# A change to a kernel

A Trainium2 kernel in Tile. Each change is traced through the code before it is run; then its result is given, and at the end why.

## The inputs

From the reference program:

~~~python
D_MODEL = 1024
BATCH = 1
SEQ = 256
DEPTH = 2
GLA_HEADS = 4
GLA_VW = D_MODEL // 2
GLA_DV = GLA_VW // GLA_HEADS
GLA_KW = GLA_VW // 2
GLA_DK = GLA_KW // GLA_HEADS
GLA_LORA = 16
GLA_TAU = 16.0
GLA_CHUNK = 64
RWKV_W = D_MODEL - GLA_VW
RWKV_HEAD = 64
RWKV_HEADS = RWKV_W // RWKV_HEAD
RWKV_W_LORA = 32
RWKV_A_LORA = 32
RWKV_G_LORA = 96
RWKV_LNX_EPS = 64e-5
ATT_HEADS = 8
ATT_HEAD = D_MODEL // ATT_HEADS
IDX_HEADS = 8
IDX_DIM = 64
TOPK_MAX = 256
Q_BLOCK = 128
ROPE_THETA = 10000.0
NEG = -1e30
PEER_HEADS = 8
PEER_DKEY = 128
PEER_NKEYS = 128
PEER_N_EXPERTS = PEER_NKEYS * PEER_NKEYS
PEER_TOPK = 16
PEER_TOKEN_BLOCK = 128
DN_ALPHA = (2 * DEPTH) ** 0.25
DN_BETA = (8 * DEPTH) ** -0.25
LN_EPS = 1e-5
N_EVEN = (DEPTH + 1) // 2
N_ODD = DEPTH // 2
GLA_SPLITS = (GLA_KW, GLA_KW, GLA_VW, GLA_VW, GLA_LORA)
RWKV_SPLITS = (RWKV_W, RWKV_W, RWKV_W, RWKV_W_LORA, RWKV_A_LORA, RWKV_G_LORA)
GLA_IN = sum(GLA_SPLITS)
RWKV_IN = sum(RWKV_SPLITS)
F32 = jnp.float32
def setup_inputs(seed: int = 0) -> dict:
    key = jax.random.key(seed)
    ks = iter(jax.random.split(key, 32))
    def nrm(shape, scale):
        return jax.random.normal(next(ks), shape, F32) * scale
    E, O, L, D = N_EVEN, N_ODD, DEPTH, D_MODEL
    return {
        'x': nrm((BATCH, SEQ, D), 1.0),
        'even_w_in': nrm((E, D, EVEN_IN), D ** -0.5),
        'gla_a_w2': nrm((E, GLA_LORA, GLA_KW), GLA_LORA ** -0.5),
        'gla_a_b': nrm((E, GLA_KW), 0.1),
        'gla_norm_g': 1.0 + nrm((E, GLA_DV), 0.05),
        'rwkv_mu': jax.random.uniform(next(ks), (E, RWKV_IN), F32, 0.0, 1.0),
        'rwkv_w0': jax.random.uniform(next(ks), (E, RWKV_W), F32, -6.5, -1.5),
        'rwkv_w2': nrm((E, RWKV_W_LORA, RWKV_W), 0.1 * RWKV_W_LORA ** -0.5),
        'rwkv_a0': nrm((E, RWKV_W), 0.1),
        'rwkv_a2': nrm((E, RWKV_A_LORA, RWKV_W), 0.5 * RWKV_A_LORA ** -0.5),
        'rwkv_g2': nrm((E, RWKV_G_LORA, RWKV_W), 2.0 * RWKV_G_LORA ** -0.5),
        'rwkv_k_k': 0.85 + nrm((E, RWKV_W), 0.05),
        'rwkv_k_a': 1.0 + nrm((E, RWKV_W), 0.05),
        'rwkv_r_k': nrm((E, RWKV_HEADS, RWKV_HEAD), 0.1),
        'rwkv_lnx_g': 1.0 + nrm((E, RWKV_W), 0.05),
        'rwkv_lnx_b': nrm((E, RWKV_W), 0.02),
        'even_w_out': nrm((E, D, D), DN_BETA * D ** -0.5),
        'odd_w_in': nrm((O, D, ODD_IN), D ** -0.5),
        'odd_w_out': nrm((O, D, D), DN_BETA * D ** -0.5),
        'mix_ln_g': 1.0 + nrm((L, D), 0.05),
        'mix_ln_b': nrm((L, D), 0.02),
        'peer_w_q': nrm((L, D, PEER_HEADS * PEER_DKEY), D ** -0.5),
        'peer_sub_keys': nrm((L, PEER_HEADS, 2, PEER_NKEYS, PEER_DKEY // 2), (PEER_DKEY // 2) ** -0.5),
        'peer_u': nrm((L, PEER_N_EXPERTS, D), D ** -0.5),
        'peer_v': nrm((L, PEER_N_EXPERTS, D), DN_BETA * PEER_HEADS ** -0.5),
        'ffn_ln_g': 1.0 + nrm((L, D), 0.05),
        'ffn_ln_b': nrm((L, D), 0.02),
    }
def setup_inputs(seed=0):
    import zlib
    import numpy as np
    out = dict(_drawn_inputs(seed))
    spreads = {}
    factors = {'gla_a_b': 4.795,
     'gla_norm_g': 4.148,
     'rwkv_w2': 8.0,
     'rwkv_a0': 3.375,
     'rwkv_k_k': 3.316,
     'rwkv_k_a': 2.895,
     'rwkv_lnx_g': 3.068,
     'rwkv_lnx_b': 5.055}
    for name, (base, spread) in spreads.items():
        noise = np.random.default_rng([zlib.crc32(name.encode()), seed]).standard_normal(out[name].shape)
        drawn = base * np.exp(spread * noise) if base else spread * noise
        out[name] = __import__('jax').numpy.asarray(drawn.astype(out[name].dtype))
    for name, factor in factors.items():
        out[name] = (out[name] * factor).astype(out[name].dtype)
    return out
~~~

## The kernel

This version passes the check below. Parts that the changes do not touch are left out, as marked.

~~~python
import math
from contextlib import ExitStack
import numpy as np
import concourse.bass as bass
import concourse.tile as tile
from concourse import mybir
from concourse._compat import with_exitstack
F32 = mybir.dt.float32
F32R = mybir.dt.float32r
U32 = mybir.dt.uint32
BF16 = mybir.dt.bfloat16
AF = mybir.ActivationFunctionType
OP = mybir.AluOpType
AX = mybir.AxisListType
PSUM = bass.MemoryType.PSUM
P = 128
T = 256
# ... lines 18 to 21 left out
KAPPA = math.exp(-0.5)
# ... lines 23 to 27 left out
NC = sum(na * nb for _, na, nb in CAND)
RATE = 1.35
PC = {}
def _cols():
    n = 0
    for name, w in (("w0", 4), ("a0", 4), ("kk", 4), ("ka", 4), ("rk", 4), ("lg", 4), ("lb", 4), ("mu", 14),
                    ("ab", 2), ("gn", 1)):
        PC[name] = n
# ... lines 36 to 41 stand in the diff
    def __init__(self, ctx, tc, a, stop):
        self.tc, self.nc, self.a, self.stop = tc, tc.nc, a, stop
# ... lines 44 to 50 stand in the diff
        self.w_ps = pool("wps", 4, space=PSUM)
        self.qi = 0
    def dma(self):
        return self.nc.sync
    def load_raw(self, src, n=2048):
        t = self.raw.tile([P, 2048], F32, name="raw")
        self.dma().dma_start(t[:, :n], src)
        return t
    def pair_t(self, w, i):
        n = w.shape[-1]
# ... lines 61 to 66 left out
        h = self.hl.tile([P, 1024], F32R, name="wh")
# ... lines 68 to 71 left out
    def tiles(self, src, n):
        for i in range(n):
            if i % 2 == 0:
                raw = self.load_raw(src(i // 2))
            yield self.split(raw, i % 2)
    def proj(self, out, h, l, xh, xl):
        mm = self.nc.tensor.matmul
# ... lines 79 to 83 left out
    def accum(self, acc, ch, cl, vh, vl, first, last):
        mm = self.nc.tensor.matmul
        for tb in range(2):
            c = slice(tb * P, (tb + 1) * P)
            for n, (x, y) in enumerate(((ch, vh), (ch, vl), (cl, vh))):
                for dh in range(2):
                    mm(acc[tb * 2 + dh], x[:, c], y[:, dh * 512:(dh + 1) * 512],
                       start=first and n == 0, stop=last and n == 2)
    def wps(self):
        return self.w_ps.tile([P, 512], F32, name="wps")
    def accs(self):
        return [self.acc_ps.tile([P, 512], F32, name="acc") for _ in range(4)]
# ... lines 96 to 99 left out
        self.ident = c[:, 0:P]
        self.iota = c[:, P:2 * P]
        self.ones = c[:, 2 * P:3 * P]
        self.iota16 = self.const.tile([P, 16, 16], BF16, name="iota16")
        nc.gpsimd.tensor_copy(self.iota16, c[:, 3 * P:3 * P + 16].unsqueeze(2).to_broadcast([P, 16, 16]))
        e = self.const.tile([P, 2], F32, name="eps")
        nc.vector.memset(e[:, 0:1], LN_EPS)
        nc.vector.memset(e[:, 1:2], LNX_EPS)
        self.eps = e
# ... lines 109 to 111 left out
    def transpose_x(self):
        nc = self.nc
        xh = self.xp.tile([P, 8, T], F32R, name="xh")
        xl = self.xp.tile([P, 8, T], F32R, name="xl")
        for tb in range(2):
            for g in range(2):
# ... lines 118 to 122 left out
                pv = p.rearrange("p (k t) -> p k t", k=4)
                nc.scalar.copy(xh[o], pv)
                nc.vector.tensor_sub(xl[o], pv, xh[o].bitcast(F32))
        self.xh, self.xl = xh, xl
    def layer_norm(self, acc, row):
        nc = self.nc
        gb = self.load_raw(ap(self.a["ln"], row * 2048, [[0, P], [1, 2048]]))
        for tb in range(2):
# ... lines 131 to 133 left out
            for dh in range(2):
                s = slice(dh * 512, (dh + 1) * 512)
                nc.vector.scalar_tensor_tensor(x[:, s], x[:, s], SQ2, acc[tb * 2 + dh], op0=OP.mult, op1=OP.add)
                nc.vector.bn_stats(st[:, dh * 6:dh * 6 + 6], x[:, s])
            nc.vector.bn_aggr(ag[:, 0:2], st)
            nc.scalar.activation(ag[:, 2:3], ag[:, 1:2], AF.Sqrt, bias=self.eps[:, 0:1], scale=1.0)
            nc.vector.reciprocal(ag[:, 3:4], ag[:, 2:3])
            nc.vector.tensor_scalar(x, x, ag[:, 0:1], ag[:, 3:4], op0=OP.subtract, op1=OP.mult)
            nc.vector.tensor_mul(x, x, gb[:, :1024])
            nc.vector.tensor_add(x, x, gb[:, 1024:])
    def out_proj(self, w, ct_h, ct_l):
        acc = self.accs()
        for k, (h, l) in enumerate(self.tiles(lambda i: self.pair_n(w, i), 8)):
            self.accum(acc, ct_h[:, k], ct_l[:, k], h, l, k == 0, k == 7)
        return acc
    def peer(self, layer):
        nc, a = self.nc, self.a
        V = nc.vector
        with ExitStack() as ctx:
            cp = ctx.enter_context(self.tc.tile_pool(name="cbuf", bufs=1))
            pk = ctx.enter_context(self.tc.tile_pool(name="pk", bufs=1))
# ... lines 155 to 186 left out
            for i, (h, l) in enumerate(self.tiles(lambda i: self.pair_t(u, i), P)):
# ... lines 188 to 190 left out
                if i % 2:
                    m = state["m"]
                    pv = p.rearrange("p (i t) -> p i t", i=2)
# ... lines 194 to 196 left out
                    if m:
                        tmp = pk.tile([P, 2, T], F32, name="ge")
# ... lines 199 to 210 left out
            acc = self.accs()
# ... lines 212 to 222 left out
        V = nc.vector
        p = self.acc_ps.tile([P, 512], F32, name="acc")
# ... lines 225 to 238 left out
    def route(self, tb, qT, sk, scratch, picks):
        nc = self.nc
        V = nc.vector
# ... lines 242 to 268 left out
        for a0, na, nb in CAND:
# ... lines 270 to 286 left out
        fl = u()
        V.tensor_copy(fl, pos)
        V.tensor_scalar(q, pos, 8, None, op0=OP.bitwise_and)
        V.tensor_add(q, q, pos)
        V.tensor_scalar(m, pos, 32, None, op0=OP.is_ge)
        V.copy_predicated(fl, m, q)
        q, m = u(), u()
        V.tensor_scalar(q, pos, 12, None, op0=OP.bitwise_and)
        V.tensor_scalar(q, q, 3, 16, op0=OP.mult, op1=OP.add)
        V.tensor_add(q, q, pos)
        V.tensor_scalar(m, pos, 48, None, op0=OP.is_ge)
        V.copy_predicated(fl, m, q)
        q, m = u(), u()
        V.tensor_scalar(q, pos, 16, 896, op0=OP.mult, op1=OP.subtract)
        V.tensor_scalar(m, pos, 64, None, op0=OP.is_ge)
# ... lines 302 to 322 left out
        V.tensor_sub(gt, best, best[:, :, 0:1].to_broadcast([P, 8, 16]))
        nc.scalar.activation(gt, gt, AF.Exp)
        sm = scratch(16)
        V.tensor_reduce(sm[:, 0:8], gt, axis=AX.X, op=OP.add)
        V.reciprocal(sm[:, 8:16], sm[:, 0:8])
        V.tensor_mul(gt, gt, sm[:, 8:16].unsqueeze(2).to_broadcast([P, 8, 16]))
        p = self.wps()
        for c in range(3):
# ... lines 331 to 486 stand in the diff
                for hh in range(2):
                    h = slice(hh * 64, hh * 64 + 64)
                    n = 2 * j + hh
                    art = ar[h, q].rearrange("p a t -> p (a t)")
# ... lines 491 to 518 stand in the diff
                        if lvl < 6:
                            mm(p[:, n * P:(n + 1) * P], Tt[c][:, n4 + n], x[:, n], start=True, stop=True)
                        mm(q[:, n * P:(n + 1) * P], x[:, n], Tt[c][:, n4 + n], start=True, stop=True)
                    if lvl < 6:
# ... lines 523 to 535 stand in the diff
                    mm(p[:, j * P:(j + 1) * P], ar[:, 2 * j + c, 0], S0[:, j], start=j == 0, stop=False,
# ... lines 537 to 598 stand in the diff
        V.scalar_tensor_tensor(fl(z), fl(z), 0.0, fl(e), op0=OP.min, op1=OP.subtract)
        b = mp.tile([P, 2, 4, 64], F32, name="b")
        bf = b.rearrange("p j n t -> p (j n t)")
        for j in range(2):
            V.tensor_tensor_scan(b[:, j].rearrange("p n t -> p (n t)"), self.reset[:, 0:T], z[:, j], 0.0,
                                 op0=OP.mult, op1=OP.add)
# ... lines 605 to 608 left out
        S.activation(fl(e), bf, AF.Exp, scale=1.0 / 16)
        V.scalar_tensor_tensor(fl(qi), fl(gq), 0.125, fl(e), op0=OP.mult, op1=OP.mult)
        S.activation(fl(ki), bf, AF.Exp, scale=-1.0 / 16)
        V.tensor_mul(fl(ki), fl(ki), fl(gk))
        ko = mp.tile([P, 2, T], F32, name="ko", tag="e")
        bl = b[:, :, :, 63]
        S.activation(dec, bl, AF.Exp, scale=1.0 / 16)
        for j in range(2):
# ... lines 617 to 623 stand in the diff
                nc.tensor.transpose(p[:, c * T + j * P:c * T + (j + 1) * P], ko[:, j, c * P:(c + 1) * P], self.ident)
        S.copy(fl(koT), p)
        AT = mp.tile([P, 8, P], F32, name="AT")
        nc.gpsimd.memset(AT, 0.0)
        for c in range(2):
            for hh in range(2):
                p = self.wps()
                h = slice(hh * 64, hh * 64 + 64)
# ... lines 632 to 637 left out
        for n in range(3):
            t = slice((n % 2) * 64, (n % 2) * 64 + 64)
            for j in range(2):
                p = self.wps()
                for hh in range(2):
                    h, hd = slice(hh * 64, hh * 64 + 64), 2 * j + hh
                    mm(p[h, :P], koT[t, n // 2, hd * 64:(hd + 1) * 64], gvT[t, n // 2, hd * P:(hd + 1) * P],
                       start=True, stop=True)
                if n == 0:
                    S.copy(St[:, j, 0], p[:, :P])
                else:
                    V.scalar_tensor_tensor(St[:, j, n], St[:, j, n - 1], dec[:, j, n:n + 1], p[:, :P], op0=OP.mult,
                                           op1=OP.add)
        o = mp.tile([P, 4, T], F32, name="o")
        sq = mp.tile([P, 4, T], F32, name="osq", tag="AT")
        for hd in range(4):
            j, hh = divmod(hd, 2)
            h = slice(hh * 64, hh * 64 + 64)
            p = self.wps()
            for c in range(2):
                mm(p[:, c * P:(c + 1) * P], gvT[:, c, hd * P:(hd + 1) * P], AT[:, c * 4 + hd], start=c == 0,
                   stop=False, skip_group_check=True)
            for n in range(1, 4):
                mm(p[:, n * 64:(n + 1) * 64], St[h, j, n - 1], qi[h, j, n * 64:(n + 1) * 64], start=False,
                   stop=n == 3, skip_group_check=True)
# ... lines 663 to 680 stand in the diff
        nc, a = self.nc, self.a
        V, S, mm = nc.vector, nc.scalar, nc.tensor.matmul
        scale = 128 ** -0.5
        with ExitStack() as ctx:
            mp = ctx.enter_context(self.tc.tile_pool(name="ds", bufs=1))
            tmp = ctx.enter_context(self.tc.tile_pool(name="dst", bufs=2))
# ... lines 687 to 690 left out
            cs = {64: (dc[:, o:o + T], dc[:, o + T:o + 2 * T]), 32: (dc[:, o + 2 * T:o + 3 * T], dc[:, o + 3 * T:o + 4 * T])}
            causal = [dc[:, o + 4 * T:o + 5 * T].bitcast(U32), dc[:, o + 5 * T:o + 6 * T].bitcast(U32)]
# ... lines 693 to 700 left out
            src = lambda i: ap(a["win1"], i * P * 2048, [[2048, P], [1, 2048]])
            dest = [None, (ki, 32)] + [(qi[:, j], 32) for j in range(4)] + [(k, 64), None] + \
# ... lines 703 to 735 left out
            cth = self.xp.tile([P, 8, T], F32R, name="xh")
            ctl = self.xp.tile([P, 8, T], F32R, name="xl")
            for tb in range(2):
                W = (tb + 1) * P
# ... lines 740 to 742 left out
                for h in range(0, 8, 2):
                    p = self.wps()
                    pv = p.rearrange("p (h s) -> p h s", h=2)[:, :, :W]
# ... lines 746 to 755 left out
                for h in range(8):
                    V.tensor_scalar(pr[:, h, :W], pr[:, h, :W], st[:, 2, h:h + 1], None, op0=OP.mult)
                for sb in range(tb + 1):
                    for h4 in range(0, 8, 4):
                        p = self.wps()
                        for h in range(4):
                            nc.tensor.transpose(p[:, h * P:(h + 1) * P], pr[:, h4 + h, sb * P:(sb + 1) * P], self.ident)
                        S.copy(pT[:, sb, h4:h4 + 4].rearrange("p h t -> p (h t)"), p)
                for h4 in range(0, 8, 4):
                    p = self.wps()
                    for sb in range(tb + 1):
                        mm(p, vn[:, sb], pT[:, sb, h4:h4 + 4].rearrange("p h t -> p (h t)"), start=sb == 0, stop=sb == tb)
                    pv = p.rearrange("p (h t) -> p h t", h=4)
                    S.copy(cth[:, h4:h4 + 4, ts], pv)
                    V.tensor_sub(ctl[:, h4:h4 + 4, ts], pv, cth[:, h4:h4 + 4, ts].bitcast(F32))
            return self.out_proj(a["wout"][1], cth, ctl)
    def indexer(self, tmp, mp, qi, ki, wi, causal, causf, madd):
        nc = self.nc
        V, S, mm = nc.vector, nc.scalar, nc.tensor.matmul
        for tb in range(2):
            W = (tb + 1) * P
            ts = slice(tb * P, (tb + 1) * P)
            sc = mp.tile([P, T], F32, name="sc", bufs=2)
            for j in range(4):
                ps = [self.wps(), self.wps()]
                for hh in range(2):
                    r = slice(hh * 64, hh * 64 + 64)
                    mm(ps[hh][:, :W], qi[r, j, ts], ki[r, :W], start=True, stop=True)
                for hh in range(2):
                    rl = tmp.tile([P, T], F32, name="rl")
# ... lines 786 to 801 left out
    def dump(self, name, t):
        if self.stop and name in self.stop:
            self.nc.sync.dma_start(self.stop[name], t)
def layout(x, even_w_in, gla_a_w2, gla_a_b, gla_norm_g, rwkv_mu, rwkv_w0, rwkv_w2, rwkv_a0, rwkv_a2, rwkv_g2,
# ... lines 806 to 819 left out
    gq, gk, gv, gg, gal, r, k, v, wl, al, gl = np.split(
        w, np.cumsum([256, 256, 512, 512, 16, 512, 512, 512, 32, 32]), axis=1)
    z = lambda n: np.zeros((D, n), np.float32)
    win0 = np.concatenate([wl, al, z(64), gl, gal, z(16), k, r, v, gq, gk, gv, gg], 1)
    mu = rwkv_mu[0]
    mr, mk, mv, mw, ma, mg = np.split(mu, np.cumsum([512, 512, 512, 32, 32]))
    zz = lambda n: np.zeros(n, np.float32)
    mu = np.concatenate([mw, ma, zz(64), mg, zz(32), mk, mr, mv])
    pc = np.concatenate([t.reshape(-1, P) for t in (
        rwkv_w0[0], rwkv_a0[0], rwkv_k_k[0], rwkv_k_a[0], rwkv_r_k[0], rwkv_lnx_g[0], rwkv_lnx_b[0], mu,
        gla_a_b[0], gla_norm_g[0])], 0).T
    lora = np.zeros((P, 1280), np.float32)
    lora[0:32, 0:512] = rwkv_w2[0]
    lora[32:64, 0:512] = rwkv_a2[0]
# ... lines 834 to 846 stand in the diff
        m = (i // (2 * s) == j // (2 * s)) & (i // s % 2 == 1) & (j // s % 2 == 0)
        lvm[:, n] = m.T
    q, k, v, qi, ki, wi = np.split(odd_w_in[0], np.cumsum([1024, 128, 128, 512, 64]), axis=1)
    win1 = np.concatenate([wi, z(120), ki, ki, qi, k, v, q], 1)
    dcst = np.zeros((P, 2 * P + 6 * T), np.float32)
    dcst[:, 0:P] = (i // 64 != j // 64) & (i % 64 == j % 64)
    dcst[:, P:2 * P] = (i // 64 == j // 64) & (i % 64 // 32 != j % 64 // 32) & (i % 32 == j % 32)
    for n, dim in ((0, 128), (1, 64)):
        half = dim // 2
        inv = (np.float32(10000.0) ** (-np.arange(0, dim, 2, dtype=np.float32) / np.float32(dim))).astype(np.float32)
# ... lines 857 to 895 left out
~~~

## The check

Each version is built for the chip and then run in the instruction-level simulator with its race detector on. The run must end, and the outputs must be finite and agree with the reference within bounds. A version can fail by a data race, a semaphore race, a deadlock, NaN or inf, wrong values, a read of memory that it has not written, or a refusal by the build. The simulator fills memory that was never written with NaN and refuses most reads of bytes that still belong to an earlier tile. Tile gives a tile its slot at its first write; tiles of one tag take their slots in the order in which the code first writes them, while other ready work may be reordered; a deadlock over slots is found when the kernel is built.

## Change 1, to the kernel above

~~~diff
--- before.py
+++ after.py
@@ -36,6 +36,7 @@
         n += w
     return n
 NPC = _cols()
+MC = 1856 + T
 def ap(t, offset, dims):
     return bass.AP(tensor=t.tensor, offset=t.offset + offset, ap=dims)
 class Core:
@@ -44,7 +45,7 @@
         pool = lambda name, bufs, **k: ctx.enter_context(tc.tile_pool(name=name, bufs=bufs, **k))
         self.const = pool("const", 1)
         self.raw = pool("raw", 2)
-        self.hl = pool("hl", 3)
+        self.hl = pool("hl", 2)
         self.xp = pool("xp", 1)
         self.small = pool("small", 2)
         self.acc_ps = pool("acc", 4, space=PSUM)
@@ -331,156 +332,190 @@
             nc.tensor.transpose(p[:, c * P:(c + 1) * P], pk[:, c].rearrange("p h k -> p (h k)"), self.ident)
         nc.scalar.copy(picks[:, :, ts], p[:, :384].rearrange("p (c t) -> p c t", c=3))
         yield 1.0
-    def mixer_consts(self, pool):
-        nc, a = self.nc, self.a
-        m = pool.tile([P, 5 * P + T], F32, name="mcst")
-        nc.sync.dma_start(m, a["mcst"])
-        self.blk = m[:, 0:P]
-        self.m_strict = m[:, P:2 * P].bitcast(U32)
-        self.m_incl = m[:, 2 * P:3 * P].bitcast(U32)
-        self.m_gla = m[:, 3 * P:4 * P].bitcast(U32)
-        self.m_first = m[:, 4 * P:5 * P].bitcast(U32)
-        self.reset = m[:, 5 * P:]
     def even(self):
         nc, a = self.nc, self.a
         V, S, mm = nc.vector, nc.scalar, nc.tensor.matmul
+        fl = lambda t: t.rearrange("p j t -> p (j t)")
+        g8 = lambda t: t.rearrange("p j (c t) -> p (j c) t", c=2)
         with ExitStack() as ctx:
             mp = ctx.enter_context(self.tc.tile_pool(name="ev", bufs=1))
-            tmp = ctx.enter_context(self.tc.tile_pool(name="evt", bufs=2))
-            self.mixer_consts(mp)
-            pc = mp.tile([P, NPC], F32, name="pc")
+            tile = lambda p, name, *shape, **k: p.tile([P, *shape], F32, name=name, **k)
+            pc = tile(mp, "pc", NPC)
             nc.sync.dma_start(pc, a["pc"])
-            lw = mp.tile([P, 1280], F32, name="lw")
-            nc.sync.dma_start(lw, a["lora"])
+            m = tile(mp, "mcst", MC)
+            nc.sync.dma_start(m, a["mcst"])
+            self.blk, self.bsum, self.osum = m[:, 0:P], m[:, P:P + 32], m[:, P + 32:P + 64]
+            self.bsel = m[:, 192:704].rearrange("p (j c) -> p j c", j=4)
+            self.osel = m[:, 704:1216].rearrange("p (j c) -> p j c", j=4)
+            self.m_ll = m[:, 1216:1728].bitcast(U32)
+            self.m_gla = m[:, 1728:1856].bitcast(U32)
+            self.reset = m[:, 1856:1856 + T]
             col = lambda n, j, w=1: pc[:, PC[n] + j:PC[n] + j + w]
-            t4 = lambda name, n=4: mp.tile([P, n, T], F32, name=name)
-            wagl, kin, rin, vin = t4("wagl", 2), t4("k"), t4("r"), t4("v")
-            rkv = [wagl[:, j] for j in range(2)] + [t[:, j] for t in (kin, rin, vin) for j in range(4)]
-            gq, gk, gg = t4("gq", 2), t4("gk", 2), t4("gg")
-            gvT = mp.tile([P, 2, 512], F32, name="gvT")
+            g, bon = tile(mp, "g", 4, T), tile(mp, "bon", 4, T)
+            ar, bh, kh = tile(mp, "ar", 8, 2, P), tile(mp, "bh", 8, P), tile(mp, "kh", 8, P)
+            vT, kT, bT = tile(mp, "vT", 2, 512), tile(mp, "kT", 512), tile(mp, "bT", 512)
+            dsc = tile(mp, "dsc", 4)
+            omu = tile(mp, "omu", 14)
+            V.tensor_scalar(omu, col("mu", 0, 14), -1.0, 1.0, op0=OP.mult, op1=OP.add)
+            gq, gk, gg = tile(mp, "gq", 2, T), tile(mp, "gk", 2, T), tile(mp, "gg", 4, T)
+            gvT = tile(mp, "gvT", 2, 512)
+            z = tile(mp, "z", 2, T)
             src = lambda i: ap(a["win0"], i * P * 2048, [[2048, P], [1, 2048]])
-            dest = [gq[:, 0], gq[:, 1], gk[:, 0], gk[:, 1]] + [None] * 4 + [gg[:, j] for j in range(4)]
-            for j, (h, l) in enumerate(self.tiles(src, 26)):
+            stream = self.tiles(src, 26)
+            def project():
+                h, l = next(stream)
                 p = self.wps()
                 self.proj(p[:, :T], h, l, self.xh, self.xl)
-                if j < 14:
-                    pt = tmp.tile([P, T + 1], F32, name="pt", tag="x4")
-                    V.memset(pt[:, 0:1], 0.0)
-                    S.copy(pt[:, 1:], p[:, :T])
-                    df = tmp.tile([P, T], F32, name="df", tag="Mt")
-                    V.tensor_sub(df, pt[:, 0:T], pt[:, 1:])
-                    V.scalar_tensor_tensor(rkv[j], df, col("mu", j), pt[:, 1:], op0=OP.mult, op1=OP.add)
-                elif 18 <= j < 22:
-                    gvc = tmp.tile([P, T], F32, name="df", tag="Mt")
+                return p
+            def shifted(n, dst):
+                for j in range(4 if n else 2):
+                    i = j + (0, 2, 6, 10)[n]
+                    p = project()
+                    S.activation(dst[:, j], p[:, :T], AF.Copy, scale=omu[:, i:i + 1])
+                    V.scalar_tensor_tensor(dst[:, j, 1:], p[:, :T - 1], col("mu", i), dst[:, j, 1:], op0=OP.mult,
+                                           op1=OP.add)
+            with self.tc.tile_pool(name="pre", bufs=1) as pp:
+                t4 = lambda name: tile(pp, name, 4, T)
+                lw, wagl = tile(pp, "lw", 1280), tile(pp, "wagl", 2, T)
+                nc.sync.dma_start(lw, a["lora"])
+                shifted(0, wagl)
+                wa, gl = wagl[:, 0], wagl[:, 1]
+                hb = tile(pp, "hb", 8)
+                V.tensor_scalar(hb, col("w0", 0, 8), 0.5, None, op0=OP.mult)
+                th, sg = tile(pp, "th", T), tile(pp, "sg", T)
+                S.activation(th[0:32], wa[0:32], AF.Tanh)
+                S.activation(sg[0:96], gl[0:96], AF.Tanh, scale=0.5)
+                V.tensor_scalar(sg[0:96], sg[0:96], 0.5, 0.5, op0=OP.mult, op1=OP.add)
+                sw, av = t4("sw"), t4("av")
+                for j in range(4):
+                    c = slice(j * P, (j + 1) * P)
+                    p, q, o = self.wps(), self.wps(), self.wps()
+                    mm(p[:, :T], lw[0:32, c], th[0:32], start=True, stop=True)
+                    mm(q[:, :T], lw[32:64, c], wa[32:64], start=True, stop=True)
+                    mm(o[:, :T], lw[0:96, 512 + j * P:512 + (j + 1) * P], sg[0:96], start=True, stop=True)
+                    S.activation(sw[:, j], p[:, :T], AF.Tanh, bias=hb[:, j:j + 1], scale=0.5)
+                    S.activation(av[:, j], q[:, :T], AF.Tanh, bias=hb[:, 4 + j:5 + j], scale=0.5)
+                    S.copy(g[:, j], o[:, :T])
+                p = self.wps()
+                for j in range(2):
+                    mm(p[:, j * T:(j + 1) * T], lw[96:128, 1024 + j * P:1024 + (j + 1) * P], gl[96:128], start=True,
+                       stop=True)
+                for j in range(2):
+                    S.activation(z[:, j], p[:, j * T:(j + 1) * T], AF.Identity, bias=col("ab", j), scale=1.0)
+                V.tensor_scalar(fl(sw), fl(sw), 0.5, 0.5, op0=OP.mult, op1=OP.add)
+                V.tensor_scalar(fl(av), fl(av), 0.5, 0.5, op0=OP.mult, op1=OP.add)
+                cs, ep, em = tile(pp, "cs", 8, P + 1), tile(pp, "ep", 8, P + 1), tile(pp, "em", 8, P)
+                V.memset(cs[:, :, 0:1], 0.0)
+                for j in range(8):
+                    V.tensor_tensor_scan(cs[:, j, 1:], self.ones, g8(sw)[:, j], 0.0, op0=OP.mult, op1=OP.add)
+                mid = tile(pp, "mid", 8)
+                V.tensor_copy(mid, cs[:, :, 64])
+                V.tensor_sub(dsc, mid[:, 0::2], cs[:, 0::2, P])
+                V.tensor_sub(dsc, dsc, mid[:, 1::2])
+                S.activation(dsc, dsc, AF.Exp, scale=KAPPA)
+                V.tensor_sub(cs, cs, mid.unsqueeze(2).to_broadcast([P, 8, P + 1]))
+                S.activation(ep, cs, AF.Exp, scale=-KAPPA)
+                S.activation(em, cs[:, :, 1:], AF.Exp, scale=KAPPA)
+                k = t4("k")
+                shifted(1, k)
+                kk, sq = t4("kkn"), t4("sq")
+                for j in range(4):
+                    V.tensor_scalar(kk[:, j], k[:, j], col("kk", j), None, op0=OP.mult)
+                S.activation(fl(sq), fl(kk), AF.Square)
+                p = self.inv_norm(pp, sq, self.bsum, self.bsel, None)
+                for j in range(0, 4, 2):
+                    V.tensor_mul(fl(kk[:, j:j + 2]), fl(kk[:, j:j + 2]), p[j // 2])
+                k2 = t4("k2")
+                for j in range(4):
+                    V.tensor_scalar(k2[:, j], av[:, j], 1.0, col("ka", j), op0=OP.subtract, op1=OP.mult)
+                V.scalar_tensor_tensor(k2, k2, 1.0, k, op0=OP.add, op1=OP.mult)
+                V.scalar_tensor_tensor(ar[:, :, 0], g8(kk), -1.0, ep[:, :, 0:P], op0=OP.mult, op1=OP.mult)
+                V.tensor_mul(kk, kk, av)
+                V.tensor_mul(bh, g8(kk), em)
+                V.tensor_mul(kh, g8(k2), em)
+                r = t4("r")
+                shifted(2, r)
+                V.tensor_mul(ar[:, :, 1], g8(r), ep[:, :, 1:])
+                v = t4("v")
+                shifted(3, v)
+                for j in range(4):
+                    V.scalar_tensor_tensor(bon[:, j], r[:, j], col("rk", j), k2[:, j], op0=OP.mult, op1=OP.mult)
+                for j in range(0, 4, 2):
+                    p = self.wps()
+                    mm(p, self.blk, fl(bon[:, j:j + 2]), start=True, stop=True)
+                    V.tensor_mul(fl(bon[:, j:j + 2]), fl(v[:, j:j + 2]), p)
+                sm = tile(pp, "sm", 8)
+                for c in range(2):
+                    p = self.wps()
+                    for j in range(4):
+                        nc.tensor.transpose(p[:, j * P:(j + 1) * P], v[:, j, c * P:(c + 1) * P], self.ident)
+                    pv = p.rearrange("p (h i) -> p h i", h=8)
+                    V.tensor_reduce(sm, pv, axis=AX.X, op=OP.add)
+                    V.scalar_tensor_tensor(vT[:, c].rearrange("p (h i) -> p h i", h=8),
+                                           sm.unsqueeze(2).to_broadcast([P, 8, 64]), -1.0 / 64, pv,
+                                           op0=OP.mult, op1=OP.add)
+                for src_, d in ((kh, kT), (bh, bT)):
+                    p = self.wps()
+                    for j in range(4):
+                        nc.tensor.transpose(p[:, j * P:(j + 1) * P], src_[:, 2 * j], self.ident)
+                    S.copy(d, p)
+                for j in range(4):
+                    V.tensor_scalar(bon[:, j], bon[:, j], col("lb", j), None, op0=OP.add)
+                V.tensor_mul(bon, bon, g)
+                for j in range(4):
+                    V.tensor_scalar(g[:, j], g[:, j], col("lg", j), None, op0=OP.mult)
+            cth = self.xp.tile([P, 8, T], F32R, name="xh")
+            ctl = self.xp.tile([P, 8, T], F32R, name="xl")
+            with self.tc.tile_pool(name="post", bufs=1) as pp:
+                self.wkv(pp, ar, bh, kh, vT, kT, bT, dsc, g, bon, cth, ctl)
+                for dst in (gq, gk):
+                    for j in range(2):
+                        S.copy(dst[:, j], project()[:, :T])
+                for j in range(4):
+                    p = project()
+                    gvc = tile(pp, "gvc", T)
                     S.copy(gvc, p[:, :T])
                     p = self.wps()
                     for b in range(2):
                         nc.tensor.transpose(p[:, b * P:(b + 1) * P], gvc[:, b * P:(b + 1) * P], self.ident)
-                    S.copy(gvT[:, :, (j - 18) * P:(j - 17) * P], p[:, :T].rearrange("p (b e) -> p b e", b=2))
-                else:
-                    S.copy(dest[j - 14], p[:, :T])
-            cth = self.xp.tile([P, 8, T], F32R, name="xh")
-            ctl = self.xp.tile([P, 8, T], F32R, name="xl")
-            self.gla(mp, tmp, gq, gk, gvT, gg, wagl[:, 1], lw, col, cth, ctl)
-            self.rwkv(mp, tmp, wagl, kin, rin, vin, lw, col, cth, ctl)
-            return self.out_proj(a["wout"][0], cth, ctl)
-    def sigmoid(self, out, in_, nbias):
-        nc = self.nc
-        nc.scalar.activation(out, in_, AF.Exp, bias=nbias, scale=-1.0)
-        nc.vector.tensor_scalar(out, out, 1.0, None, op0=OP.add)
-        nc.vector.reciprocal(out, out)
-    def rwkv(self, mp, tmp, wagl, k, r, v, lw, col, cth, ctl):
+                    S.copy(gvT[:, :, j * P:(j + 1) * P], p[:, :T].rearrange("p (b e) -> p b e", b=2))
+                for j in range(4):
+                    S.copy(gg[:, j], project()[:, :T])
+                self.gla(pp, gq, gk, gvT, gg, z, col, cth, ctl)
+                return self.out_proj(a["wout"][0], cth, ctl)
+    def inv_norm(self, pool, sq, sums, sel, eps, scale=1.0, n=4):
         nc = self.nc
         V, S, mm = nc.vector, nc.scalar, nc.tensor.matmul
-        t4 = lambda name, tag=None: mp.tile([P, 4, T], F32, name=name, tag=tag or name)
-        wa, gl = wagl[:, 0], wagl[:, 1]
-        fl = lambda t: t.rearrange("p j t -> p (j t)")
-        nb = mp.tile([P, 8], F32, name="nb")
-        V.tensor_scalar(nb, col("w0", 0, w=8), -1.0, None, op0=OP.mult)
-        th = mp.tile([P, T], F32, name="th")
-        S.activation(th[0:32], wa[0:32], AF.Tanh)
-        sg = mp.tile([P, T], F32, name="sg")
-        S.activation(sg[0:96], gl[0:96], AF.Exp, scale=-1.0)
-        V.tensor_scalar(sg[0:96], sg[0:96], 1.0, None, op0=OP.add)
-        V.reciprocal(sg[0:96], sg[0:96])
-        sw, av, g = t4("sw"), t4("av"), t4("g")
+        N = sq.shape[-1]
+        p = self.wps()
         for j in range(4):
-            c = slice(j * P, (j + 1) * P)
-            p, q, o = self.wps(), self.wps(), self.wps()
-            mm(p[:, :T], lw[0:32, c], th[0:32], start=True, stop=True)
-            mm(q[:, :T], lw[32:64, c], wa[32:64], start=True, stop=True)
-            mm(o[:, :T], lw[0:96, 512 + j * P:512 + (j + 1) * P], sg[0:96], start=True, stop=True)
-            self.sigmoid(sw[:, j], p[:, :T], nb[:, j:j + 1])
-            self.sigmoid(av[:, j], q[:, :T], nb[:, 4 + j:5 + j])
-            S.copy(g[:, j], o[:, :T])
-        cs = mp.tile([P, 8, P + 1], F32, name="cs")
-        V.memset(cs[:, :, 0:1], 0.0)
+            mm(p[32 * j:32 * j + 32, :N], sums, sq[:, j], start=True, stop=True)
+        r = pool.tile([P, N], F32, name="rn")
+        if eps is None:
+            S.activation(r, p[:, :N], AF.Sqrt)
+            V.tensor_scalar(r, r, 1e-12, None, op0=OP.max)
+        else:
+            S.activation(r, p[:, :N], AF.Sqrt, bias=eps, scale=scale)
+        V.reciprocal(r, r)
+        out = []
+        per = 512 // N
         for j in range(4):
-            for c in range(2):
-                x = sw[:, j, c * P:(c + 1) * P]
-                V.tensor_tensor_scan(cs[:, 2 * j + c, 1:], self.ones, x, 0.0, op0=OP.mult, op1=OP.add)
-        mid = mp.tile([P, 8], F32, name="mid")
-        V.tensor_copy(mid, cs[:, :, 64])
-        dsc = mp.tile([P, 4], F32, name="dsc")
-        V.tensor_sub(dsc, mid[:, 0::2], cs[:, 0::2, P])
-        V.tensor_sub(dsc, dsc, mid[:, 1::2])
-        S.activation(dsc, dsc, AF.Exp, scale=KAPPA)
-        V.tensor_sub(cs, cs, mid.unsqueeze(2).to_broadcast([P, 8, P + 1]))
-        ep = mp.tile([P, 8, P + 1], F32, name="ep")
-        S.activation(ep, cs, AF.Exp, scale=-KAPPA)
-        em = mp.tile([P, 8, P], F32, name="em")
-        S.activation(em, cs[:, :, 1:], AF.Exp, scale=KAPPA)
-        kk, sq = t4("kkn"), t4("sq", "kh")
-        for j in range(4):
-            V.tensor_scalar(kk[:, j], k[:, j], col("kk", j), None, op0=OP.mult)
-        S.activation(fl(sq), fl(kk), AF.Square)
-        for j in range(0, 4, 2):
-            p = self.wps()
-            mm(p, self.blk, fl(sq[:, j:j + 2]), start=True, stop=True)
-            S.activation(fl(sq[:, j:j + 2]), p, AF.Sqrt)
-        V.tensor_scalar(fl(sq), fl(sq), 1e-12, None, op0=OP.max)
-        V.reciprocal(fl(sq), fl(sq))
-        V.tensor_mul(kk, kk, sq)
-        k2 = t4("k2")
-        for j in range(4):
-            V.tensor_scalar(k2[:, j], av[:, j], 1.0, col("ka", j), op0=OP.subtract, op1=OP.mult)
-        V.scalar_tensor_tensor(k2, k2, 1.0, k, op0=OP.add, op1=OP.mult)
-        bon = t4("bon", "sw")
-        for j in range(4):
-            V.scalar_tensor_tensor(bon[:, j], r[:, j], col("rk", j), k2[:, j], op0=OP.mult, op1=OP.mult)
-        for j in range(0, 4, 2):
-            p = self.wps()
-            mm(p, self.blk, fl(bon[:, j:j + 2]), start=True, stop=True)
-            V.tensor_mul(fl(bon[:, j:j + 2]), fl(v[:, j:j + 2]), p)
-        ar = mp.tile([P, 8, 2, P], F32, name="ar")
-        bh = mp.tile([P, 8, P], F32, name="bh")
-        kh = mp.tile([P, 8, P], F32, name="kh")
-        g8 = lambda t: t.rearrange("p j (c t) -> p (j c) t", c=2)
-        V.scalar_tensor_tensor(ar[:, :, 0], g8(kk), -1.0, ep[:, :, 0:P], op0=OP.mult, op1=OP.mult)
-        V.tensor_mul(ar[:, :, 1], g8(r), ep[:, :, 1:])
-        V.tensor_mul(kk, kk, av)
-        V.tensor_mul(bh, g8(kk), em)
-        V.tensor_mul(kh, g8(k2), em)
-        vT = mp.tile([P, 2, 512], F32, name="vT")
-        kT = mp.tile([P, 512], F32, name="kT")
-        bT = mp.tile([P, 512], F32, name="bT")
-        for src, c, d in ((g8(v), 0, vT[:, 0]), (g8(v), 1, vT[:, 1]), (kh, 0, kT), (bh, 0, bT)):
-            p = self.wps()
-            for j in range(4):
-                nc.tensor.transpose(p[:, j * P:(j + 1) * P], src[:, 2 * j + c], self.ident)
-            S.copy(d, p)
-        half = lambda name, tags: [mp.tile([P, 8, P], F32, name=name + str(c), tag=tags[c]) for c in range(2)]
-        LbT, LkT = half("LbT", ("k", "r")), half("LkT", ("v", "cs"))
-        RbT, RkT = half("RbT", ("ep", "em")), half("RkT", ("av", "kkn"))
-        Tn = [mp.tile([P, 8, P], F32, name=f"Tn{c}") for c in range(2)]
-        Tt = [mp.tile([P, 8, P], F32, name=f"Tt{c}") for c in range(2)]
-        masks = mp.tile([P, 7, P], F32, name="lvm", tag="lw")
+            if j % per == 0:
+                out.append(self.wps())
+            mm(out[-1][:, (j % per) * N:(j % per + 1) * N], sel[:, j], r, start=True, stop=True)
+        return out
+    def wkv(self, pp, ar, bh, kh, vT, kT, bT, dsc, g, bon, cth, ctl):
+        nc = self.nc
+        V, S, mm = nc.vector, nc.scalar, nc.tensor.matmul
+        f = lambda t: t.rearrange("p n t -> p (n t)")
+        bc = lambda m, n: m.unsqueeze(1).to_broadcast([P, n, P])
+        LL = [pp.tile([P, 8, 4, P], F32, name=f"LL{c}") for c in range(2)]
+        Tn = [pp.tile([P, 8, P], F32, name=f"Tn{c}") for c in range(2)]
+        Tt = [pp.tile([P, 8, P], F32, name=f"Tt{c}") for c in range(2)]
+        masks = pp.tile([P, 7, P], F32, name="lvm")
         nc.sync.dma_start(masks, self.a["lvm"])
-        bc = lambda m, n: m.unsqueeze(1).to_broadcast([P, n, P])
         for c in range(2):
-            for t in (LbT, LkT, RbT, RkT):
-                nc.gpsimd.memset(t[c], 0.0)
-            nc.gpsimd.tensor_copy(Tn[c], bc(self.ident, 8))
+            nc.gpsimd.memset(LL[c], 0.0)
         for c in range(2):
             for j in range(4):
                 q = 2 * j + c
@@ -491,28 +526,27 @@
                     p = self.wps()
                     mm(p[:, 0:T], bh[h, q], art, start=True, stop=True)
                     mm(p[:, T:], kh[h, q], art, start=True, stop=True)
-                    V.copy_predicated(LbT[c][:, n], self.m_strict, p[:, 0:P])
-                    V.copy_predicated(RbT[c][:, n], self.m_incl, p[:, P:2 * P])
-                    V.copy_predicated(LkT[c][:, n], self.m_strict, p[:, 2 * P:3 * P])
-                    V.copy_predicated(RkT[c][:, n], self.m_incl, p[:, 3 * P:])
-                    p = self.wps()
-                    mm(p[:, :P], ar[h, q, 0], bh[h, q], start=True, stop=True)
-                    V.copy_predicated(Tn[c][:, n], self.m_first, p[:, :P])
+                    V.copy_predicated(LL[c][:, n].rearrange("p a t -> p (a t)"), self.m_ll, p)
+        LbT, RbT, LkT, RkT = ([LL[c][:, :, i] for c in range(2)] for i in range(4))
         self.dump("LbT", LbT[0])
         for c in range(2):
             V.tensor_mul(Tt[c], LbT[c], bc(masks[:, 0], 8))
             V.tensor_add(Tt[c], Tt[c], bc(self.ident, 8))
+            for n4 in range(0, 8, 4):
+                p = self.wps()
+                for n in range(4):
+                    nc.tensor.transpose(p[:, n * P:(n + 1) * P], Tt[c][:, n4 + n], self.ident)
+                S.copy(f(Tn[c][:, n4:n4 + 4]), p)
         for lvl in range(1, 7):
             for c in range(2):
                 for n4 in range(0, 8, 4):
                     s4 = slice(n4, n4 + 4)
-                    f = lambda t: t.rearrange("p n t -> p (n t)")
-                    M = tmp.tile([P, 4, P], F32, name="Mt")
+                    M = pp.tile([P, 4, P], F32, name="Mt", bufs=2)
                     V.tensor_mul(M, LbT[c][:, s4], bc(masks[:, lvl], 4))
                     p = self.wps()
                     for n in range(4):
                         mm(p[:, n * P:(n + 1) * P], M[:, n], Tn[c][:, n4 + n], start=True, stop=True)
-                    x = tmp.tile([P, 4, P], F32, name="x4")
+                    x = pp.tile([P, 4, P], F32, name="x4", bufs=2)
                     S.copy(f(x), p)
                     p, q = self.wps(), self.wps()
                     for n in range(4):
@@ -523,13 +557,13 @@
                         V.tensor_add(f(Tn[c][:, s4]), f(Tn[c][:, s4]), p)
                     V.tensor_add(f(Tt[c][:, s4]), f(Tt[c][:, s4]), q)
         self.dump("Tt", Tt[0])
-        SA = mp.tile([P, 2, 512], F32, name="SA", tag="bh")
-        S0 = mp.tile([P, 4, P], F32, name="S0")
+        SA = pp.tile([P, 2, 512], F32, name="SA")
+        S0 = pp.tile([P, 4, P], F32, name="S0")
         nc.gpsimd.memset(S0, 0.0)
-        y = t4("y", "kh")
         heads = [(j, hh, 2 * j + hh, slice(hh * 64, hh * 64 + 64), slice(j * P + hh * 64, j * P + hh * 64 + 64))
                  for j in range(4) for hh in range(2)]
         for c in range(2):
+            tc_ = slice(c * P, (c + 1) * P)
             p = self.wps()
             if c:
                 for j in range(4):
@@ -537,62 +571,46 @@
                        skip_group_check=True)
             for j, hh, n, h, e in heads:
                 mm(p[:, e], LkT[c][:, n], vT[:, c, e], start=c == 0 and n == 0, stop=n == 7, skip_group_check=True)
-            rhs = tmp.tile([P, 512], F32, name="x4")
+            rhs = pp.tile([P, 512], F32, name="rhs")
             S.copy(rhs, p)
             p = self.wps()
             for j, hh, n, h, e in heads:
                 mm(p[:, e], Tt[c][:, n], rhs[:, e], start=True, stop=True)
             S.copy(SA[:, c], p)
+            if c == 0:
+                p = self.wps()
+                for j in range(4):
+                    e = slice(j * P, (j + 1) * P)
+                    mm(p[:, e], kT[:, e], vT[:, c, e], start=True, stop=False)
+                    mm(p[:, e], bT[:, e], SA[:, c, e], start=False, stop=True)
+                for hh in range(2):
+                    h = slice(hh * 64, hh * 64 + 64)
+                    V.tensor_mul(S0[h, :, h], p.rearrange("p (j i) -> p j i", j=4)[h, :, h],
+                                 dsc[h].unsqueeze(2).to_broadcast([64, 4, 64]))
+            p = self.wps()
             for j in range(4):
-                p = self.wps()
+                o = p[:, j * P:(j + 1) * P]
                 if c:
-                    mm(p[:, :P], S0[:, j], ar[:, 2 * j + c, 1], start=True, stop=False, skip_group_check=True)
+                    mm(o, S0[:, j], ar[:, 2 * j + c, 1], start=j == 0, stop=False, skip_group_check=True)
                 for _, hh, n, h, e in heads[2 * j:2 * j + 2]:
-                    mm(p[h, :P], SA[:, c, e], RbT[c][:, n], start=c == 0, stop=False, skip_group_check=True)
-                    mm(p[h, :P], vT[:, c, e], RkT[c][:, n], start=False, stop=True, skip_group_check=True)
-                S.copy(y[:, j, c * P:(c + 1) * P], p[:, :P])
-                if c == 0:
-                    p = self.wps()
-                    mm(p[:, :P], kT[:, j * P:(j + 1) * P], vT[:, c, j * P:(j + 1) * P], start=True, stop=False)
-                    mm(p[:, :P], bT[:, j * P:(j + 1) * P], SA[:, c, j * P:(j + 1) * P], start=False, stop=True)
-                    for hh in range(2):
-                        h = slice(hh * 64, hh * 64 + 64)
-                        S.activation(S0[h, j, h], p[h, h], AF.Copy, scale=dsc[h, j:j + 1])
-        self.dump("y", y)
-        self.head_norm(tmp, y, t4("sq2", "k2"))
-        for j in range(4):
-            V.tensor_scalar(y[:, j], y[:, j], col("lg", j), col("lb", j), op0=OP.mult, op1=OP.add)
-        V.tensor_add(y, y, bon)
-        V.tensor_mul(y, y, g)
-        S.copy(cth[:, 4:8], y)
-        V.tensor_sub(ctl[:, 4:8], y, cth[:, 4:8].bitcast(F32))
-    def head_norm(self, tmp, y, sq):
-        nc = self.nc
-        V, S, mm = nc.vector, nc.scalar, nc.tensor.matmul
-        for j in range(0, 4, 2):
-            yj = y[:, j:j + 2].rearrange("p j t -> p (j t)")
-            sj = sq[:, j:j + 2].rearrange("p j t -> p (j t)")
-            p = self.wps()
-            mm(p, self.blk, yj, start=True, stop=True)
-            V.scalar_tensor_tensor(yj, p, -1.0 / 64, yj, op0=OP.mult, op1=OP.add)
-            S.activation(sj, yj, AF.Square)
-            p = self.wps()
-            mm(p, self.blk, sj, start=True, stop=True)
-            S.activation(sj, p, AF.Sqrt, bias=self.eps[:, 1:2], scale=1.0 / 64)
-            V.reciprocal(sj, sj)
-            V.tensor_mul(yj, yj, sj)
-    def gla(self, mp, tmp, gq, gk, gvT, gg, gal, lw, col, cth, ctl):
+                    mm(o[h], SA[:, c, e], RbT[c][:, n], start=c == 0 and j == 0, stop=False, skip_group_check=True)
+                    mm(o[h], vT[:, c, e], RkT[c][:, n], start=False, stop=True, skip_group_check=True)
+            yc = pp.tile([P, 4, P], F32, name="yc")
+            S.copy(yc, p.rearrange("p (j t) -> p j t", j=4))
+            sq = pp.tile([P, 4, P], F32, name="sq")
+            S.activation(sq, yc, AF.Square)
+            rs = self.inv_norm(pp, sq, self.bsum, self.bsel, self.eps[:, 1:2], 1.0 / 64)[0]
+            V.tensor_mul(yc, yc, rs.rearrange("p (j t) -> p j t", j=4))
+            V.tensor_mul(yc, yc, g[:, :, tc_])
+            V.tensor_add(yc, yc, bon[:, :, tc_])
+            S.copy(cth[:, 4:8, tc_], yc)
+            V.tensor_sub(ctl[:, 4:8, tc_], yc, cth[:, 4:8, tc_].bitcast(F32))
+            self.dump("y%d" % c, yc)
+    def gla(self, mp, gq, gk, gvT, gg, z, col, cth, ctl):
         nc = self.nc
         V, S, mm = nc.vector, nc.scalar, nc.tensor.matmul
         fl = lambda t: t.rearrange("p j t -> p (j t)")
-        z = mp.tile([P, 2, T], F32, name="z")
         e = mp.tile([P, 2, T], F32, name="e")
-        p = self.wps()
-        for j in range(2):
-            mm(p[:, j * T:(j + 1) * T], lw[96:128, 1024 + j * P:1024 + (j + 1) * P], gal[96:128], start=True,
-               stop=True)
-        for j in range(2):
-            S.activation(z[:, j], p[:, j * T:(j + 1) * T], AF.Identity, bias=col("ab", j), scale=1.0)
         V.scalar_tensor_tensor(fl(e), fl(z), -1.0, fl(z), op0=OP.mult, op1=OP.max)
         S.activation(fl(e), fl(e), AF.Exp, scale=-1.0)
         S.activation(fl(e), fl(e), AF.Ln, bias=self.ones[:, 0:1], scale=1.0)
@@ -617,7 +635,7 @@
             V.tensor_sub(v4(ko)[:, j], bl[:, j].unsqueeze(2).to_broadcast([P, 4, 64]), b[:, j])
         S.activation(fl(ko), fl(ko), AF.Exp, scale=1.0 / 16)
         V.tensor_mul(fl(ko), fl(ko), fl(gk))
-        koT = mp.tile([P, 2, T], F32, name="koT", tag="z")
+        koT = mp.tile([P, 2, T], F32, name="koT")
         p = self.wps()
         for c in range(2):
             for j in range(2):
@@ -663,18 +681,13 @@
             S.copy(o[:, hd], p[:, :T])
         self.dump("o", o)
         S.activation(fl(sq), fl(o), AF.Square)
+        rs = self.inv_norm(mp, sq, self.osum, self.osel, self.eps[:, 0:1], 1.0 / P)
+        S.activation(fl(sq), fl(gg), AF.Tanh, scale=0.5)
+        V.tensor_scalar(fl(sq), fl(sq), 0.5, 0.5, op0=OP.mult, op1=OP.add)
+        V.tensor_mul(fl(sq), fl(sq), fl(gg))
+        V.scalar_tensor_tensor(fl(o), fl(o), col("gn", 0), fl(sq), op0=OP.mult, op1=OP.mult)
         for j in range(0, 4, 2):
-            p = self.wps()
-            s = fl(sq[:, j:j + 2])
-            mm(p, self.ones, s, start=True, stop=True)
-            S.activation(s, p, AF.Sqrt, bias=self.eps[:, 0:1], scale=1.0 / P)
-        V.reciprocal(fl(sq), fl(sq))
-        V.scalar_tensor_tensor(fl(o), fl(o), col("gn", 0), fl(sq), op0=OP.mult, op1=OP.mult)
-        S.activation(fl(sq), fl(gg), AF.Exp, scale=-1.0)
-        V.tensor_scalar(fl(sq), fl(sq), 1.0, None, op0=OP.add)
-        V.reciprocal(fl(sq), fl(sq))
-        V.tensor_mul(fl(sq), fl(sq), fl(gg))
-        V.tensor_mul(fl(o), fl(o), fl(sq))
+            V.tensor_mul(fl(o[:, j:j + 2]), fl(o[:, j:j + 2]), rs[j // 2])
         S.copy(cth[:, 0:4], o)
         V.tensor_sub(ctl[:, 0:4], o, cth[:, 0:4].bitcast(F32))
     def dsa(self):
@@ -834,13 +847,17 @@
     lora[0:96, 512:1024] = rwkv_g2[0]
     lora[96:112, 1024:1280] = gla_a_w2[0]
     i, j = np.arange(P)[:, None], np.arange(P)[None, :]
-    mcst = np.zeros((P, 5 * P + T), np.float32)
+    mcst = np.zeros((P, MC), np.float32)
     mcst[:, 0:P] = i // 64 == j // 64
-    mcst[:, P:2 * P] = i < j
-    mcst[:, 2 * P:3 * P] = i <= j
-    mcst[:, 3 * P:4 * P] = (i <= j) & (i // 64 == j // 64)
-    mcst[:, 4 * P:5 * P] = (i // 2 == j // 2) & (i > j)
-    mcst[:, 5 * P:] = np.arange(T) % 64 != 0
+    k = np.arange(32)[None, :]
+    mcst[:, P:P + 32] = k == i // 64
+    mcst[:, P + 32:P + 64] = k == 0
+    for n in range(4):
+        mcst[:, 192 + n * P:192 + (n + 1) * P] = i == 32 * n + j // 64
+        mcst[:, 704 + n * P:704 + (n + 1) * P] = i == 32 * n
+        mcst[:, 1216 + n * P:1216 + (n + 1) * P] = (i <= j) if n % 2 else (i < j)
+    mcst[:, 1728:1856] = (i <= j) & (i // 64 == j // 64)
+    mcst[:, 1856:] = np.arange(T) % 64 != 0
     lvm = np.zeros((P, 7, P), np.float32)
     for n in range(7):
         s = 1 << n
~~~

### Trace

1. The diff, hunk by hunk.
 - `MC = 1856 + T` gives 2112 columns for `mcst`.
 - Pool `hl` goes from 3 to 2 buffers.
 - `even` is rewritten. Pool `ev` (1 buffer) is kept and `evt` is gone. New pools `pre` and `post` are opened one after the other, and projections 0..25 are drawn lazily from `stream`.
 - `inv_norm` is new: sums on partitions 32j, a square root, and a broadcast through `sel`; it uses tags `wps` and `rn`.
 - `wkv` replaces `rwkv`. It has merged `LL`, an S0 update, tiles `rhs`, `yc`, `sq` with one buffer each, and writes of `cth[:, 4:8]` per chunk.
 - `gla` takes `z` ready made, gives `koT` its own tag, and changes the norm and gate.
 - `layout` gets new `mcst` columns.

2. Constants. `mcst` slices: 0..128 `blk`, 128..160 `bsum`, 160..192 `osum`, 192..704 `bsel`, 704..1216 `osel`, 1216..1728 `m_ll`, 1728..1856 `m_gla`, 1856..2112 `reset`. The host writes the same ranges, and n = 0..3 ends at 704, 1216 and 1728. The mask order is strict, inclusive, strict, inclusive. The matmuls write b·a, b·r, k·a, k·r, and `LbT, RbT, LkT, RkT` take i = 0..3 in that order. This closes.

3. Does the new token shift lose column 0? `dst[:, j]` is written whole as (1−mu)·p. Then `dst[:, j, 1:]` adds mu·p[:T−1]. Column 0 gets (1−mu)·p[0], which is p0 + mu·(0−p0) of the old form. Offsets 0, 2, 6, 10 match the order wagl, k, r, v. This closes.

4. `inv_norm` operands. Each matmul has M=32 and writes partitions 32j..32j+31, which is one quadrant, with `start=True`. The Trainium skill's PSUM page says the bits are kept per bank and quadrant, so the four starts do not disturb each other, and all 128 partitions are written. Unused rows are 0. With `eps is None` they become 1e-12 and then 1e12, and `sel` multiplies them by 0, so they stay finite. For N=256, `per` is 2 and two tiles come out; for N=128 one tile comes out. `bsel` row 32n + j//64 matches `bsum` column i//64. This closes.

5. Output group in `wkv`, c=0: for j=0 the `RbT` matmul of each hh has `start` true on partitions 0..63 and then 64..127, so all four quadrants of the bank are cleared. For j=1..3 the bits of their columns are clear, so the first write overwrites and the next one adds. For c=1 the `S0` matmul at j=0 starts on all 128 partitions, and all later ones add or overwrite correctly. This closes.

6. The centred values. `vT` gets pv − sum/64 over each head's 64 columns. Output y is linear in v through both `vT` and `SA`, so y comes out centred. The state product uses the same `vT`. `lb` is folded in as g·(bon+lb) and `lg` as g·lg, and `bon` is multiplied by `g` before `g` is scaled. This closes.

7. `Tn` is now the transpose of `Tt` after level 0, which gives the identity plus the first sub-diagonal blocks, as `m_first` did. `transpose` writes `p`, and `S.copy` moves it. This closes.

8. Space. `ev`: 8448 + 8192 + 7×4096 + 5×2048 = 55552, plus 288 of small padded tiles, is 55840. `post` from the visible shapes: LL 32768, Tn and Tt 16384, masks 3584, Mt and x4 8192, SA 4096, S0/rhs/yc/sq 8192, rn 1024, gvc 1024. The `gla` tiles e, b and koT, with qi and ki taken at 2048 each, make 10240; AT and o are 8192. St, taken at 3072 from its indices, and dec, 32, complete about 96800. With raw 16384, hl 16384 (if its second tile equals `wh`) and xp 16384 the total is 201792. The limit is about 212,800, which leaves about 11,000. The const and small tiles and the residual `x` stand partly in omitted lines, so the total cannot be finished. The same sum for the passing code is about 200576, so the growth is about 1216 bytes. This stays open and does not carry the verdict.

9. Who uses the single slots of `xh` and `xl`? `self.xp = pool("xp", 1)`. `transpose_x` creates `xh = self.xp.tile(..., name="xh")` and keeps it as `self.xh`. `project()` runs `self.proj(p[:, :T], h, l, self.xh, self.xl)`. In the new `even`, `shifted(0..3)` makes 2+4+4+4 = 14 such calls. Then `cth = self.xp.tile([P, 8, T], F32R, name="xh")` asks for the same tag. After it, `self.wkv(...)` runs, and only after that come twelve more `project()` calls (gq, gk, gv, gg). Before the change all 26 calls preceded the first write of `cth`.

10. Can the first write of `cth` get its slot? That write is `S.copy(cth[:, 4:8, tc_], yc)` in chunk c=0 of `wkv`. The tag has one slot, owned by `self.xh`, and its release depends on all its accessors. Among these are the matmuls of `project()` 14..25. So this write must wait until those twelve projections have run. The same holds for `ctl` against `self.xl`.

11. Could the scheduler run those projections first? They do not read `cth`, and the stream's raw and split tiles are independent of it. Each, however, first writes a `p = self.wps()`. Tiles of tag `wps` are first written in code order, so every `wps` tile of chunk c=1 comes before them. Those are followed by hand:
 - c=1: the first `p` goes through `S.copy(rhs, p)`. `rhs` of c=0 was read only by the `Tt` matmuls, so this runs.
 - The second `p` goes to `SA[:, 1]`, which runs.
 - The third `p` holds the outputs, and its matmuls run. Its reader is `S.copy(yc, ...)`, which writes the second `yc`.
 - `yc` has one buffer. The first `yc` is still needed by `S.copy(cth[:, 4:8, tc_], yc)` and `V.tensor_sub(ctl[:, 4:8, tc_], yc, ...)`, which are blocked by step 10. So the second `yc` gets no slot.
 - The fourth tile is `p` in `inv_norm`. Its matmul reads `sq`, made from the second `yc`, so its first write never becomes ready.
 The `wps` tiles of `project()` 14..25 stand behind that fourth tile.

12. The cycle is therefore: write of `cth` → release of `self.xh` → matmuls of `project()` 14..25 → their `wps` tiles after `inv_norm`'s in c=1 → second `yc` → release of the first `yc` → write of `cth`. More PSUM slots do not break it, since the block is in the order of first writes. No priority choice avoids it.

13. Does `hl` at 2 matter? Each pair is consumed by one `proj` or `accum` before the next is needed, so one live pair suffices in the visible loops. The even index loads `raw` and the odd one reuses it. No further cycle appears there.

14. Weighing. The arithmetic of the rewrite holds at each place followed. The slot cycle over `xh`/`xl` and `yc`/`wps` is certain on every schedule and is found when the kernel is built. A refusal for space is possible but cannot be shown. The forecast is a deadlock over slots.

Verdict before the run: it deadlocks (chance of passing: 4 in 100).

### Result

The version deadlocked.

~~~text
DeadlockException: Deadlock detected!
Tile wh_1546 (needed by I-1548, InstTensorCopy from kernel.py::70) is waiting for a slot of tag 'wh' (without tag= or offset=, a tile's tag is its name) of pool 'hl' (bufs=2); all of that tag's slots are held by wh_1484, wh_1514.
Tile raw_1678 (needed by I-1679, InstDMACopy from kernel.py::58) is waiting for a slot of tag 'raw' (without tag= or offset=, a tile's tag is its name) of pool 'raw' (bufs=2); all of that tag's slots are held by raw_1544, raw_1606.
Tile ko_1889 (needed by I-1891, InstTensorTensor from kernel.py::635) is waiting for a slot of tag 'e' of pool 'post' (bufs=1); all of that tag's slots are held by e_1874.
Tile xh_749 (needed by I-1412, InstTensorCopy from kernel.py::606) is waiting for a slot of tag 'xh' (without tag= or offset=, a tile's tag is its name) of pool 'xp' (bufs=1); all of that tag's slots are held by xh_85.
Tile yc_1460 (needed by I-1461, InstTensorCopy from kernel.py::599) is waiting for a slot of tag 'yc' (without tag= or offset=, a tile's tag is its name) of pool 'post' (bufs=1); all of that tag's slots are held by yc_1392.
If the tiles on a line above must be live at the same time, raise bufs= for their tag or give some of them another tag.
  line 909, in kernel: with tile.TileContext(nc) as tc:
~~~

## Trying a fix

Steps 9 to 12 found this fault: `xh_749` (I-1412) waits for `xh_85`, and `yc_1460` (I-1461) for `yc_1392`; the `wh`, `raw` and `ko` lines are downstream. `wkv` must hold its result outside `xp`, and `cth` be first written after all `project()` calls; `bon` has room.

~~~diff
--- before.py
+++ after.py
@@ -468,5 +468,5 @@
             ctl = self.xp.tile([P, 8, T], F32R, name="xl")
             with self.tc.tile_pool(name="post", bufs=1) as pp:
-                self.wkv(pp, ar, bh, kh, vT, kT, bT, dsc, g, bon, cth, ctl)
+                self.wkv(pp, ar, bh, kh, vT, kT, bT, dsc, g, bon)
                 for dst in (gq, gk):
                     for j in range(2):
@@ -482,4 +482,6 @@
                 for j in range(4):
                     S.copy(gg[:, j], project()[:, :T])
+                S.copy(cth[:, 4:8], bon)
+                V.tensor_sub(ctl[:, 4:8], bon, cth[:, 4:8].bitcast(F32))
                 self.gla(pp, gq, gk, gvT, gg, z, col, cth, ctl)
                 return self.out_proj(a["wout"][0], cth, ctl)
@@ -505,5 +507,5 @@
             mm(out[-1][:, (j % per) * N:(j % per + 1) * N], sel[:, j], r, start=True, stop=True)
         return out
-    def wkv(self, pp, ar, bh, kh, vT, kT, bT, dsc, g, bon, cth, ctl):
+    def wkv(self, pp, ar, bh, kh, vT, kT, bT, dsc, g, bon):
         nc = self.nc
         V, S, mm = nc.vector, nc.scalar, nc.tensor.matmul
@@ -603,8 +605,6 @@
             V.tensor_mul(yc, yc, rs.rearrange("p (j t) -> p j t", j=4))
             V.tensor_mul(yc, yc, g[:, :, tc_])
-            V.tensor_add(yc, yc, bon[:, :, tc_])
-            S.copy(cth[:, 4:8, tc_], yc)
-            V.tensor_sub(ctl[:, 4:8, tc_], yc, cth[:, 4:8, tc_].bitcast(F32))
-            self.dump("y%d" % c, yc)
+            V.tensor_add(bon[:, :, tc_], yc, bon[:, :, tc_])
+            self.dump("y%d" % c, bon[:, :, tc_])
     def gla(self, mp, gq, gk, gvT, gg, z, col, cth, ctl):
         nc = self.nc
~~~

The last reader of the first `yc` is now an add into `bon`, which waits for no slot, so chunk 1 and its `wps` tiles proceed. Projections 14 to 25 then release `self.xh` and `self.xl` before `cth` and `ctl` are written. `bon` is not read elsewhere after its chunk, and no tile or byte is added. Space in omitted lines, or a value or memory fault hidden by the deadlock, remains the risk; a pass is likelier than not. Chance of passing: 84 in 100.

The patched version passed the check.

The run confirms that the slot cycle is gone and that space and values hold, in the simulator only, not on a chip. The patch cures the fault for the check, with no tile added. It gives up the per-chunk write of `cth[:, 4:8]` and `ctl[:, 4:8]`, now made once after the last projection. The cause's "must hold its result outside `xp`" is too strong: calling `wkv` after the twelve projections would also break the cycle.

## Why change 1 failed

A one-buffer slot is released only after all accessors of the tile that holds it, and first writes of one tag follow code order. The order of first writes is in the description of the check. The message shows that `xh_749` waits for the slot that `xh_85` holds, and the release after all accessors is Tile's rule. The link through `wps` is likely, since no `wps` line is printed. In the earlier kernel all 26 projections preceded `cth`, so its first write never had to wait for a later reader of `self.xh`.

On a chip. The build stops while the instructions are being ordered, so no program exists and nothing reaches a chip.

The trace in hindsight. Steps 9 to 12 decided it, and they hold. Recounted: 14 projections before `cth` and 12 after; 55840 + 96800 + 49152 = 201792 bytes; 200576 for the earlier kernel. Step 8 rested on assumed sizes for `qi`, `ki`, `St` and `dec` and closed nothing. The patched version has the same pools and tiles and passed, so the space question is answered: they fit. Step 13 found no further cycle, and none showed once the first was gone. The pass also bears out the arithmetic of steps 2 to 7, whose lines the patch leaves as they were.

To carry over. When part of a loop over a held input is moved later, list every remaining reader of a tile whose slot the next tile of its tag needs, as in a one-buffer pool. A first write that the code places before those readers is not by itself a deadlock, since ready work may be reordered. It is one when something those readers need waits in turn for that write. So follow the other tags whose slots are all held and the shared PSUM tag that stand between.
